# A change to a kernel

A Trainium2 kernel in Tile. Each change is traced through the code before it is run; then its result is given, and at the end why.

## The inputs

From the reference program:

~~~python
D_MODEL = 1024
BATCH = 1
SEQ = 256
DEPTH = 2
N_EVEN = (DEPTH + 1) // 2
N_ODD = DEPTH // 2
EPS = 1e-6
LRU_WIDTH = D_MODEL // 2
LRU_BLOCKS = 8
LRU_BLOCK = LRU_WIDTH // LRU_BLOCKS
CONV_W = 4
LRU_C = 8.0
FOX_HEADS = 8
FOX_HEAD_DIM = (D_MODEL // 2) // FOX_HEADS
FOX_WIDTH = FOX_HEADS * FOX_HEAD_DIM
Q_BLOCK = 128
EVEN_SPLITS = [LRU_WIDTH, 2 * LRU_WIDTH, 2 * LRU_WIDTH + FOX_WIDTH, 2 * LRU_WIDTH + 2 * FOX_WIDTH, 2 * LRU_WIDTH + 3 * FOX_WIDTH]
EVEN_IN = 2 * LRU_WIDTH + 3 * FOX_WIDTH + FOX_HEADS
GLA_HEADS = 4
GLA_DK = (D_MODEL // 2) // GLA_HEADS
GLA_DV = D_MODEL // GLA_HEADS
GLA_RANK = 16
GLA_TAU = 16.0
GLA_CHUNK = 64
GLA_KW = GLA_HEADS * GLA_DK
GLA_VW = GLA_HEADS * GLA_DV
ODD_SPLITS = [GLA_KW, 2 * GLA_KW, 2 * GLA_KW + GLA_VW, 2 * GLA_KW + 2 * GLA_VW]
ODD_IN = 2 * GLA_KW + 2 * GLA_VW + GLA_RANK
D_FF = 2816
N_EXPERTS = 8
TOP_K = 2
D_FF_EXPERT = 3584
kernel_name = "hybrid_rglru_fox_gla_moe"
~~~

The reference program's inputs, by name, type and shape:

~~~text
x: float32 [1, 256, 1024]
norm_mix: float32 [2, 1024]
norm_ffn: float32 [2, 1024]
norm_final: float32 [1024]
ev_w_in: float32 [1, 1024, 2568]
ev_conv_w: float32 [1, 4, 512]
ev_conv_b: float32 [1, 512]
ev_ga_w: float32 [1, 8, 64, 64]
ev_ga_b: float32 [1, 512]
ev_gx_w: float32 [1, 8, 64, 64]
ev_gx_b: float32 [1, 512]
ev_lambda: float32 [1, 512]
ev_f_b: float32 [1, 8]
ev_w_out: float32 [1, 1024, 1024]
ev_ffn_w1: float32 [1, 1024, 2816]
ev_ffn_w3: float32 [1, 1024, 2816]
ev_ffn_w2: float32 [1, 2816, 1024]
od_w_in: float32 [1, 1024, 3088]
od_gate_w2: float32 [1, 16, 512]
od_gate_b: float32 [1, 512]
od_head_norm: float32 [1, 1024]
od_w_out: float32 [1, 1024, 1024]
od_router: float32 [1, 1024, 8]
od_exp_w1: float32 [1, 8, 1024, 3584]
od_exp_w3: float32 [1, 8, 1024, 3584]
od_exp_w2: float32 [1, 8, 3584, 1024]
~~~

## The kernel

This version passes the check below. Parts that the changes do not touch are left out, as marked.

~~~python
from contextlib import ExitStack, contextmanager
import concourse.bass as bass
import concourse.tile as tile
from concourse import mybir
F32 = mybir.dt.float32
F32R = mybir.dt.float32r
BF16 = mybir.dt.bfloat16
U32 = mybir.dt.uint32
I32 = mybir.dt.int32
AF = mybir.ActivationFunctionType
ALU = mybir.AluOpType
AX = mybir.AxisListType
P = 128
T = 256
NB = T // P
D = 1024
KD = D // P
# ... lines 18 to 23 left out
E8 = 8
FE = 3584
NC_E = FE // 512
HALF = E8 // 2
STEPS = [(e + s, c) for e in range(HALF) for c in range(NC_E) for s in (0, HALF)]
RAW = 3
FINE = 4
WARM = 4, 2
CUTS = 2
RAW_ORDER = "raw", "x0", "x1", "raw", "raw"
TOK_SUBS = 2
# ... lines 35 to 42 left out
def _build(ctx, tc, nc, a, out, dump, stop):
    V, S, G, PE, SP = nc.vector, nc.scalar, nc.gpsimd, nc.tensor, nc.sync
# ... lines 45 to 47 left out
    const = ctx.enter_context(pool("const"))
# ... lines 49 to 51 left out
    wsp = ctx.enter_context(pool("wsp", 1, "right"))
    spare = pool("wspare", 1, "right")
    wsq = ctx.enter_context(spare)
# ... lines 55 to 74 left out
    def load(src, name, cuts=1, between=None):
# ... lines 76 to 79 left out
        t = wraw[tag != "raw"].tile([P, 4096], F32, tag=tag, name=name)
# ... lines 81 to 88 left out
    def loose(ins):
        return ins
    def half_steps(raw, name, n=2, cuts=1):
        r, steps = [], []
        for i in range(n):
            q = slot[0] % slot[1]
            hl = (wsp, wsq)[q == 3].tile([P, 2, 2048], F32R, tag=f"w{q}", name=f"{name}s{i}")
            slot[0] += 1
            h, l = hl[:, 0, :], hl[:, 1, :]
            part = raw[:, i * 2048:(i + 1) * 2048]
# ... lines 99 to 104 left out
    def halves(raw, name, n=2, cuts=1, each=loose):
# ... lines 106 to 109 left out
    def split(dh, dl, src, each=loose, copy=S.copy):
        h = each(copy(dh, src))
        each(V.tensor_sub(dl, src, dh.bitcast(F32)))
        return h
    def mm3(ps, st, mv, first, last, each=None):
# ... lines 115 to 122 left out
    gnp = ctx.enter_context(pool("gnp"))
    def gain(i, q=S):
        g = gnp.tile([P, D], F32, tag="gn", name=f"gn{i}")
        q.dma_start(g, a["gn"][i:i + 1, :].to_broadcast([P, D]))
        return g
    g0 = gnp.tile([1, D], F32, tag="gn", name="gn0")
# ... lines 129 to 133 left out
    ident = cm[:, CM_ID:CM_ID + P]
    onesb = const.tile([P, P], BF16, name="onesb")
    tw = const.tile([P, 2, 64], F32, tag="tw", name="tw")
    triub = tw[:, 0].bitcast(BF16)
    wr = tw[:, 1].rearrange("p (k e) -> p k e", k=KD)
    mh = const.tile([P, 1], F32, name="mh")
    V.memset(mh, -0.5)
    def rstd_of(ss, n, name, scale, r=None, each=loose):
        v = sm.tile([P, n], F32, tag="rv", name=f"{name}v")
        each(V.tensor_scalar(v, ss, scale, EPS, op0=ALU.mult, op1=ALU.add))
# ... lines 144 to 148 left out
    def norm_stat(x, name, each=loose):
        xn = nrm.tile([P, D], F32, tag="xn", name=f"{name}n")
        ss = sm.tile([P, 1], F32, tag="ss", name=f"{name}s")
        each(S.activation(xn, x, AF.Square, accum_out=ss))
        return xn, rstd_of(ss, 1, name, 1.0 / D, None, each)
    def norm_half(xn, x, r, g, half, each=loose):
# ... lines 155 to 158 left out
        V.scalar_tensor_tensor(xn, x, r, g, op0=ALU.mult, op1=ALU.mult)
# ... lines 160 to 171 left out
    def proj_S(ws, xT, evac, name, mid=None, each=None):
        for hf in range(2):
            H, L = ws[hf]
            H = H.rearrange("p (k c) -> p k c", k=KD)
            L = L.rearrange("p (k c) -> p k c", k=KD)
# ... lines 177 to 185 left out
    def proj_M(ws, xT, evac, name):
        for b in range(NB):
            c = slice(b * P, (b + 1) * P)
            for i, w in enumerate(ws):
                ps = pj(f"{name}{b}{i}")
                for k in range(KD):
                    H, L = (t.rearrange("p (k c) -> p k c", c=512)[:, k % 4, :] for t in w[k // 4])
                    mm3(ps, (xT[0][:, k, c], xT[1][:, k, c]), (H, L), k == 0, k == KD - 1)
                evac(b, i, ps)
    def proj_K(w, yT, k0, name):
        for b in range(NB):
            c = slice(b * P, (b + 1) * P)
            for half in range(2):
                ps = pj(f"{name}{b}{half}")
                for k in range(4):
                    H, L = (t.rearrange("p (k c) -> p k c", c=D)[:, k % 2, half * 512:half * 512 + 512] for t in w[k // 2])
# ... lines 202 to 206 left out
    def log1p_exp_neg_abs(o, z, e, u, each=loose):
        each(S.activation(e, z, AF.Abs))
        each(S.activation(e, e, AF.Exp, scale=-1.0))
        V.tensor_scalar(u, e, 1.0, None, op0=ALU.add)
        V.scalar_tensor_tensor(e, u, 1.0, e, op0=ALU.subtract, op1=ALU.subtract)
        each(S.activation(o, u, AF.Ln))
        each(S.activation(u, o, AF.Exp, scale=-1.0))
# ... lines 214 to 217 left out
    with banks(a=2, b=2, c=2):
# ... lines 219 to 233 left out
        pin = tc.keep_in_program_order
# ... lines 235 to 247 left out
        with pool("ev") as ev:
# ... lines 249 to 254 left out
            NR = 80
# ... lines 256 to 280 left out
            part = ev.tile([NR, T], BF16, name="part")
# ... lines 282 to 335 left out
            st = ev.tile([P, 4, 3 + T], F32, tag="xr", name="st")[:, :, :T]
# ... lines 337 to 359 left out
            hl = qv
# ... lines 361 to 388 left out
            def turned(b, hp, p):
# ... lines 390 to 406 left out
            def out_part(w, yT, b, half, ps, ks):
                c = slice(b * P, (b + 1) * P)
                for k in ks:
                    H, L = (t.rearrange("p (k c) -> p k c", c=D)[:, k % 2, half * 512:half * 512 + 512] for t in w[k // 2])
                    mm3(ps, (yT[0][:, k, c], yT[1][:, k, c]), (H, L), k == 0, k == 3, pin)
            todo = [(b, hp) for b in range(NB) for hp in range(4)]
# ... lines 413 to 415 left out
            f130, more = half_steps(load(a["ffn13"][0], "f130"), "f130", cuts=2)
# ... lines 417 to 479 left out
    with banks(a=2, b=4):
        gains = gains1
        xT = fT
        with pool("fn", 2) as fn:
            acc = {(b, half): pb(f"fy{b}{half}") for b in range(NB) for half in range(2)}
            def down(s, hid, w2, b, halfs=range(2), each=None):
                H, L = (t.rearrange("p (k c) -> p k c", c=D) for t in w2)
# ... lines 487 to 491 left out
            def up_tok(s, w, hid, b, mid=None):
                c = slice(b * P, b * P + P)
                ps = pa(f"pu{s}{b}")
                for hf in range(2):
                    H, L = (t.rearrange("p (k c) -> p k c", k=KD) for t in w[hf])
# ... lines 497 to 510 left out
            def new_hid(s):
                return tuple(fn.tile([P, 2, T], F32R, tag=f"h{i}", name=f"hid{i}{s}", bufs=3) for i in range(2))
            ws, hids, w2s = {}, {}, {}
            def get_w(s, each=loose):
                ws[s] = f130 if s == 0 else halves(load(a["ffn13"][s], f"f13{s}"), f"f13{s}", each=each)
                hids[s] = new_hid(s)
            def get_w2(s):
                n = min(2, NSUB - s)
                for i, w in enumerate(halves(load(a["ffn2"][s // 2][:, :n * 2048], f"f2{s}"), f"f2{s}", n)):
# ... lines 520 to 523 left out
            split(*steps[0], pin)
            xn, r = norm_stat(res[:, 1, :], "n11", pin)
            pin(V.scalar_tensor_tensor(xn, res[:, 1, :], r, gains, op0=ALU.mult, op1=ALU.mult))
            split(*steps[1], pin)
            rests = [up_tok(0, ws[0], hids[0], 0)]
            def turn():
                rests.pop(0)()
            rests.append(up_tok(1, ws[1], hids[1], 0, lambda: to_T(xn, xT, 1, "n11", each=pin)))
            for s in range(2):
                rests.append(up_tok(s, ws[s], hids[s], 1, turn))
            turn()
            todo = list(range(TOK_SUBS))
            for s in range(TOK_SUBS, NSUB):
                get_w(s)
                hs = fn.tile([P, 2, T], F32, tag="hs", name=f"hs{s}")
                def up(hf, ps, hs=hs, hid=hids[s]):
                    if hf == 0:
                        S.activation(hs, ps, AF.Silu)
                    else:
                        V.tensor_mul(hs, hs, ps)
                        split(hid[0], hid[1], hs)
                proj_S(ws[s], xT, up, f"pf{s}", turn if rests else None)
                while todo and todo[0] < NSUB - LAST_SUBS and (len(todo) > 1 or s > TOK_SUBS):
                    d = todo.pop(0)
# ... lines 548 to 553 left out
                todo.append(s)
            for d in todo:
# ... lines 556 to 562 left out
            for b in range(NB):
                for i, d in enumerate(todo):
                    for half in range(2):
                        down(d, hids[d], w2s[d], b, (half,), pin)
                        if d == todo[-1]:
                            pin(resid(b, half, acc[b, half]))
                    if not b and i == 0:
                        split(*o_steps[0], pin)
                    if b and i == 0:
                        pin(V.scalar_tensor_tensor(xn, res[:, 0, :], r, gains2, op0=ALU.mult, op1=ALU.mult))
                        split(*o_steps[1], pin)
                    if b and i == 1:
                        to_T(xn, oT, 0, "n20", each=pin)
                        pin(S.copy(o_steps[2][0], o_steps[2][2]))
# ... lines 577 to 582 left out
    pin = tc.keep_in_program_order
    xT = oT
    def high(step):
        pin(S.copy(step[0], step[2]))
    def low(step):
        pin(V.tensor_sub(step[1], step[2], step[0].bitcast(F32)))
    def mov(w, b, ps, ks=range(KD)):
        c = slice(b * P, (b + 1) * P)
        for k in ks:
            H, L = (t.rearrange("p (k c) -> p k c", c=512)[:, k % 4, :] for t in w[k // 4])
            mm3(ps, (xT[0][:, k, c], xT[1][:, k, c]), (H, L), k == 0, k == KD - 1, pin)
    with pool("od") as od:
# ... lines 595 to 606 left out
        junk = od.tile([P, T], BF16, name="gjunk")
# ... lines 608 to 619 left out
        def value(b, i, ps):
            return pin(S.copy(v[:, b, i * 512:i * 512 + 512], ps))
        low(o_steps[2])
        ps = pj("pov00")
        mov(ov0, 0, ps)
        pin(V.scalar_tensor_tensor(xn, res[:, 1, :], r, gains2, op0=ALU.mult, op1=ALU.mult))
        split(*o_steps[3], pin)
        split(wls[0], wls[1], wl, pin)
        value(0, 0, ps)
        ps = pj("pov01")
# ... lines 630 to 632 left out
        last = value(0, 1, ps)
        with tc.issue_after(last.ins):
# ... lines 635 to 639 left out
        ps = pj("pov10")
# ... lines 641 to 648 left out
        for hp in range(2):
            pz = pb(f"pz{hp}")
            for s in range(2):
                h = 2 * hp + s
                pin(PE.matmul(pz[:, s * T:(s + 1) * T], gw2[:, h * P:(h + 1) * P], lr, start=True, stop=True))
# ... lines 654 to 658 left out
        pin(S.activation(t1, t1, AF.Exp, scale=-1.0))
        pin(V.tensor_scalar(t2, t1, 1.0, None, op0=ALU.add))
        pin(V.scalar_tensor_tensor(t1, t2, 1.0, t1, op0=ALU.subtract, op1=ALU.subtract))
        value(1, 0, ps)
        split(*steps[1], pin)
        pin(S.activation(bc, t2, AF.Ln))
        pin(S.activation(t2, bc, AF.Exp, scale=-1.0))
        ps = pj("pov11")
# ... lines 667 to 669 left out
        split(*q_steps[0], pin)
        pin(V.scalar_tensor_tensor(z, z, 0.0, bc, op0=ALU.min, op1=ALU.subtract))
        for h in range(GH):
            pin(V.tensor_tensor_scan(bc[:, h, :], keep, z[:, h, :], 0.0, op0=ALU.mult, op1=ALU.add))
# ... lines 674 to 681 left out
        pin(S.activation(eb, bc, AF.Exp, scale=tau))
        pin(S.activation(en, bc, AF.Exp, scale=-tau))
        pin(S.activation(el, z, AF.Exp, scale=tau))
        low(q_steps[1])
        def swish(b, half, ps):
            c = slice(half * 512, half * 512 + 512)
            pin(S.activation(sg[:, b, c], ps, AF.Silu))
# ... lines 689 to 697 left out
        def put_q(hf, ps):
            o = slice(2 * hf, 2 * hf + 2)
            pin(V.scalar_tensor_tensor(qd[:, o, :], ps, float(P) ** -0.5, eb[:, o, :], op0=ALU.mult, op1=ALU.mult))
            if hf == 0:
                for step in k_steps:
                    split(*step, pin)
            split(*g_steps[hf], pin)
        def put_k(hf, ps):
            o = slice(2 * hf, 2 * hf + 2)
            pin(V.tensor_mul(ki[:, o, :], en[:, o, :], ps))
            pin(V.tensor_mul(ks[:, o, :], el[:, o, :], ps))
            split(*o0_steps[hf], pin)
# ... lines 710 to 713 left out
        def inner(b):
            ps = pt_(f"pks{b}")
            c = slice(b * P, b * P + P)
            for h in range(GH):
                pin(PE.transpose(ps[:, h * P:(h + 1) * P], ks[:, h, c], ident))
            pin(S.copy(kst[:, b], ps.rearrange("p (h c) -> p h c", h=GH)))
            ps = pt_(f"psc{b}")
            for h in range(GH):
                pin(PE.matmul(ps[:, h * P:(h + 1) * P], ki[:, h, c], qd[:, h, c], start=True, stop=True))
            pin(V.copy_predicated(sT[:, b], gmask.unsqueeze(1).to_broadcast([P, GH, P]),
                                  ps.rearrange("p (h c) -> p h c", h=GH)))
        st = [t4("st0", "bc"), t4("st1", "el"), t4("st2")]
        def states(n):
            r, b = slice(GC * (n % 2), GC * (n % 2) + GC), n // 2
            for h in range(GH):
                ps = (pb, pt_)[h % 2](f"pst{h}{n}")
                pin(PE.matmul(ps[:, :T], kst[r, b, h, :], v[r, b, h * T:(h + 1) * T], start=True, stop=True))
                if n == 0:
                    pin(S.copy(st[0][:, h, :], ps[:, :T]))
                else:
                    pin(V.scalar_tensor_tensor(st[n][:, h, :], st[n - 1][:, h, :], eb[:, h, n * GC + GC - 1:n * GC + GC],
                                               ps[:, :T], op0=ALU.mult, op1=ALU.add))
        yT = pairT(act, "gT", "xT")
        def heads(b):
            pss = []
            for hp in range(2):
                ps = pj(f"pgo{b}{hp}")
                pss.append(ps)
                for s in range(2):
# ... lines 743 to 745 left out
                    if b:
                        pin(PE.matmul(q, sT[:, b, h, :], vh, start=True, stop=False))
                    for i in range(2):
                        n = 2 * b + i
                        c = slice(GC * i, GC * i + GC)
                        if not b:
                            pin(PE.matmul(q[c, :], sT[:, b, h, c], vh, start=True, stop=n == 0))
                        if n:
                            pin(PE.matmul(q[c, :], qd[:, h, n * GC:n * GC + GC], st[n - 1][:, h, :], start=False, stop=True))
                for s in range(2):
                    pin(S.activation(junk, ps[:, s * T:(s + 1) * T], AF.Square, accum_out=gss[:, b, 2 * hp + s:2 * hp + s + 1]))
            return pss
        def head_norm(b, pss, r):
            o = sg[:, b, :]
            for h in range(GH):
                c = slice(h * T, h * T + T)
                pin(V.scalar_tensor_tensor(o[:, c], pss[h // 2][:, (h % 2) * T:(h % 2) * T + T], r[:, h:h + 1],
                                           o[:, c], op0=ALU.mult, op1=ALU.mult))
# ... lines 764 to 766 left out
        pin(V.tensor_mul(wr, wr, pc[:, PC_G3:PC_G3 + KD].unsqueeze(2).to_broadcast([P, KD, E8])))
# ... lines 768 to 795 left out
        def out_part(i, w, b, half, ks=range(4)):
            if (b, half) not in acc:
                acc[b, half] = pj(f"poo{b}{half}")
            c = slice(b * P, b * P + P)
            for k in ks:
                H, L = (t.rearrange("p (k c) -> p k c", c=D)[:, k % 2, half * 512:half * 512 + 512] for t in w[k // 2])
                mm3(acc[b, half], (yT[0][:, 4 * i + k, c], yT[1][:, 4 * i + k, c]), (H, L),
                    i == 0 and k == 0, i == 1 and k == 3, pin)
        for half in range(2):
            out_part(0, oo0, 0, half)
        to_T(sg[:, 1, :], yT, 1, "go1", each=pin)
    gains = gain(3)
    mo = ctx.enter_context(pool("mo"))
    xs = mo.tile([P, NB, D], F32, name="xs")
    gates = mo.tile([P, NB, E8], F32, name="gates")
    pos = mo.tile([P, NB, E8], F32, name="pos")
    cnt = mo.tile([1, E8 + 1], I32, name="cnt")
    iota = cm[:, CM_IOTA:CM_IOTA + P]
    iota8 = cm[:, CM_I8:CM_I8 + 8]
    sel = mo.tile([P, NB, E8], BF16, name="sel")
    mx = mo.tile([P, NB, 8], F32, name="mx8")
    oh = mo.tile([P, NB, 2, E8], F32, name="oh8")
# ... lines 818 to 824 stand in the diff
    def onehots(e, off, name, pp=None, blocks=range(NB), each=loose, twice=False):
        if pp is None:
            pp = home(e).tile([P, NB, P], F32, tag="pp", name=f"{name}pp")
        for b in blocks:
            if off:
                each(V.tensor_scalar(pp[:, b, :], iota, float(off), pos[:, b, e:e + 1], op0=ALU.add, op1=ALU.is_equal))
            elif twice:
                each(V.tensor_scalar(pp[:, b, 0:64], iota[:, 0:64], pos[:, b, e:e + 1], None, op0=ALU.is_equal))
                each(V.tensor_scalar(pp[:, b, 64:], iota[:, 64:], back[:, e:e + 1], pos[:, b, e:e + 1],
                                     op0=ALU.add, op1=ALU.is_equal))
            else:
                each(V.tensor_scalar(pp[:, b, :], iota, pos[:, b, e:e + 1], None, op0=ALU.is_equal))
        return pp
    def slots(pp, e, name, each=loose):
        pt = home(e).tile([P, T], F32R, tag="pt", name=f"{name}pt")
        ps = pt_(f"{name}p")
        for b in range(NB):
            each(PE.transpose(ps[:, b * P:(b + 1) * P], pp[:, b, :], ident))
        for b in range(NB):
            each(PE.matmul(ps[:, T:T + E8], pp[:, b, :], gates[:, b, :], start=b == 0, stop=b == NB - 1))
        each(S.copy(pt, ps[:, :T]))
        gs = sm.tile([P, 1], F32, tag=f"gs{e // HALF}", name=f"{name}s")
        each(V.tensor_copy(gs, ps[:, T + e:T + e + 1]))
        return gs, pt
    def gather(pp, blocks, pss):
        for b in blocks:
            for j in range(KD // 4):
                for q in range(4):
# ... lines 853 to 863 stand in the diff
        def out_done(b, half):
            c = slice(half * 512, half * 512 + 512)
            pin(resid(b, half, acc[b, half]))
            pin(S.activation(ex.tile([P, 512], BF16, tag="pt", name=f"n3j{b}{half}"), res[:, b, c], AF.Square,
                             accum_out=s3[:, b, half:half + 1]))
        def out_gain(b, half):
            c = slice(half * 512, half * 512 + 512)
            pin(V.tensor_mul(xs[:, b, c], res[:, b, c], gains[:, c]))
        def out_scale(b):
            ss = sm.tile([P, 1], F32, tag="ss", name=f"n3s{b}")
            pin(V.tensor_add(ss, s3[:, b, 0:1], s3[:, b, 1:2]))
            rstd_of(ss, 1, f"n3{b}", 1.0 / D, rs3[:, b:b + 1])
            return pin(S.activation(xs[:, b, :], xs[:, b, :], AF.Copy, scale=rs3[:, b:b + 1]))
        def route_T(b, j):
            ps = pt_(f"n3t{b}{j}")
            for q in range(4):
                k = 4 * j + q
                pin(PE.transpose(ps[:, q * P:(q + 1) * P], res[:, b, k * P:(k + 1) * P], ident))
            mT[b, j] = (nrm if j else ex).tile([P, 4, P], F32, tag="xn" if j else "hid", name=f"mT{b}{j}")
            pin(S.copy(mT[b, j], ps.rearrange("p (q t) -> p q t", q=4)))
        def logits(b, j):
            if j == 0:
                plg[b] = pb(f"plg{b}")
            for k in range(4 * j, 4 * j + 4):
                pin(PE.matmul(plg[b][:, :E8], mT[b, j][:, k % 4, :], wr[:, k, :], start=k == 0, stop=k == KD - 1))
        def top2(b):
            lg = plg[b][:, :E8]
# ... lines 891 to 893 left out
            pin(V.tensor_tensor(oh[:, b], iota8.unsqueeze(1).to_broadcast([P, 2, E8]),
                                mi[:, 0:2].unsqueeze(2).to_broadcast([P, 2, E8]), op=ALU.is_equal))
            pin(V.tensor_add(sel[:, b, :], oh[:, b, 0, :], oh[:, b, 1, :]))
        def count(b):
            ps = pb(f"pcs{b}")
            if b:
                pin(PE.matmul(ps[:, :E8], onesb, sel[:, 0, :], start=True, stop=False))
            pin(PE.matmul(ps[:, :E8], triub, sel[:, b, :], start=b == 0, stop=True))
            pin(V.tensor_mul(pos[:, b, :], ps[:, :E8], sel[:, b, :]))
            return onehots(0, 0, "oh0", pp, (b,), pin)
        def fill(n):
            for _ in range(n):
                pin(next(g0))
# ... lines 907 to 909 left out
        m000, steps = half_steps(load(a["moe"][0, 0, 0], "m000"), "m000", cuts=2)
        first = [m000]
        for half in range(2):
# ... lines 913 to 915 left out
        for half in range(2):
# ... lines 917 to 924 left out
        for half in range(2):
# ... lines 926 to 935 left out
        pss = [pj(f"ga0{j}") for j in range(2)]
        g0 = gather(pp, range(NB), pss)
        count(0)
# ... lines 939 to 942 left out
        fill(2)
        route_T(1, 1)
        out_gain(1, 1)
        logits(1, 0)
        fill(2)
        logits(1, 1)
        scaled = out_scale(1)
        low(steps[2])
        top2(1)
        fill(4)
        count(1)
        low(steps[3])
# ... lines 955 to 961 stand in the diff
    if stop == 3:
        return done()
    wraw.append(ctx.enter_context(pool("wrawx", 1, "right")))
    wraw[1].tile([P, 4096], F32, tag="x0", name="x0")
# ... lines 966 to 972 stand in the diff
            pin(PE.matmul(ps[:, :E8], onesb, sel[:, b, :], start=b == 0, stop=b == NB - 1))
        return ps
    def route_rest(ps):
        cf = sm.tile([1, E8 + 1], F32, tag="cf", name="cf")
# ... lines 977 to 992 stand in the diff
            pin(V.tensor_scalar(w[:, 0:2], mx[:, b, 0:2], mx[:, b, 0:1], rs3[:, b:b + 1], op0=ALU.subtract, op1=ALU.mult))
            pin(S.activation(w[:, 0:2], w[:, 0:2], AF.Exp, accum_out=w[:, 2:3]))
            pin(V.reciprocal(w[:, 3:4], w[:, 2:3]))
            pin(V.tensor_scalar(w[:, 0:2], w[:, 0:2], w[:, 3:4], None, op0=ALU.mult))
            pin(V.tensor_scalar(gates[:, b, :], oh[:, b, 0, :], w[:, 0:1], None, op0=ALU.mult))
            pin(V.scalar_tensor_tensor(gates[:, b, :], oh[:, b, 1, :], w[:, 1:2], gates[:, b, :], op0=ALU.mult,
                                       op1=ALU.add))
        dump("gates", gates)
    def gated(gs, py, half, name, each=loose):
        y2 = (more if half else nrm).tile([P, 2, 512], F32R, tag="xn", name=f"{name}y{half}")
        yh, yl = y2[:, 0, :], y2[:, 1, :]
        each(S.activation(yh, py[half], AF.Copy, scale=gs))
        each(V.scalar_tensor_tensor(yl, py[half], gs, yh.bitcast(F32), op0=ALU.mult, op1=ALU.subtract))
        return yh, yl
    def scatter(pt, y2, half, name, each=loose):
        pss = [pt_(f"{name}{b}{half}") for b in range(NB)]
        for b in range(NB):
            for i in range(2):
                each(PE.matmul(pss[b], pt[:, b * P:(b + 1) * P], y2[i], start=i == 0, stop=i == 1))
        return lambda: [each(resid(b, half, pss[b])) for b in range(NB)]
    def combine(gs, pt, py, name):
        for half in range(2):
            scatter(pt, gated(gs, py, half, name), half, name)()
    def hidden_T(hs, name, each):
        ps = pt_(f"{name}t")
# ... lines 1018 to 1056 stand in the diff
            each(S.activation(hid, res[:, b, c], AF.Square, accum_out=fs[b][:, half:half + 1]))
            if not half:
                G.tensor_tensor(fins[1][:, b, :], res[:, b, c], fins[0][:, c], op=ALU.mult)
    def final_out():
        each = pin
        y = gnp.tile([P, NB, 512], F32, tag="gn", name="y")
        rs = []
        for b in range(NB):
            ss = sm.tile([P, 1], F32, tag="ss", name=f"nf{b}")
            each(V.tensor_add(ss, fs[b][:, 0:1], fs[b][:, 1:2]))
            rs.append(rstd_of(ss, 1, f"nf{b}", 1.0 / D))
        for b in range(NB):
            rg = fins[1]
            S.activation(rg[:, b, :], rg[:, b, :], AF.Copy, scale=rs[b])
            each(V.scalar_tensor_tensor(y[:, b, :], res[:, b, 512:], rs[b], fins[0][:, 512:], op0=ALU.mult, op1=ALU.mult))
            SP.dma_start(out[b * P:(b + 1) * P, 0:512], rg[:, b, :])
            SP.dma_start(out[b * P:(b + 1) * P, 512:], y[:, b, :])
    N = len(STEPS)
    order = []
    for n in range(N + 1):
        if n < N:
            order += [(n, r) for r in range(4)]
        if n:
            order += [(n, r) for r in (4, 5)]
    after, then = {}, {}
    def at(where, n, r, f, first=False):
        if n == 0:
            r = min(r, 3)
        if n == N and r < 4:
            n, r = N - 1, 5
        k = where.setdefault((n, r), [])
        k.insert(0 if first else len(k), f)
    def weights(i):
        n, r = order[i]
        e, c = STEPS[n if r < 4 else n - 1]
        half = r % 2
        cuts = CUTS if n >= N - FINE else 1
        if not half:
            raws[0] = load(a["moe"][e, c, r // 2], f"m{r // 2}{e}{c}", cuts)
        q = slot[0] % slot[1]
# ... lines 1097 to 1139 stand in the diff
            def gates_of():
                pts[e] = slots(pps[e], e, f"sl{e}", pin)
            at(then, n, 0, hots)
            at(after, n, 5, gates_of)
        if c == NC_E - 1:
            def add(half):
                adds[e, half]()
            def weighted(half):
                y2s[e, half] = gated(pts[e][0], py, half, f"cb{e}", pin)
            def spread(half):
                adds[e, half] = scatter(pts[e][1], y2s[e, half], half, f"cb{e}", pin)
            if n < N - 1:
                at(then, n + 1, 4, lambda: weighted(0))
                at(after, n + 1, 5, lambda: spread(0))
                at(then, n + 1, 5, lambda: add(0))
                at(then, n + 1, 5, lambda: weighted(1))
                w = (n + 2, 3) if n + 2 < N else (N, 4)
                at(after, *w, lambda: spread(1))
                at(then, *w, lambda: add(1))
            else:
                def fin_load():
                    fs[:] = [sm.tile([P, 2], F32, tag="fs", name=f"fs{b}") for b in range(NB)]
                    fin = act.tile([P, 2, D], F32, tag="xTh", name="fin")
                    fins[:] = fin[:, 0, :], fin[:, 1, :].rearrange("p (b c) -> p b c", b=NB)
                    S.dma_start(fins[0], a["gn"][4:5, :].to_broadcast([P, D]))
                at(then, n, 0, fin_load)
                at(then, n + 1, 4, lambda: weighted(0))
                at(then, n + 1, 5, lambda: add(0))
                at(then, n + 1, 5, lambda: weighted(1))
                at(then, n + 1, 5, lambda: final_part(0, pin))
                at(then, n + 1, 5, lambda: spread(1))
                at(then, n + 1, 5, lambda: add(1))
                middle[:] = [lambda: spread(0)]
    def tokens(e, n0, r0, rs):
        def hots():
            pps[e] = onehots(e, 0, f"oh{e}", each=pin)
        def take(j):
            if not j:
                xes[e] = expert_in(e)
            pss[j] = pt_(f"ga{e}{j}")
            for b in range(NB):
                for q in range(4):
                    k = slice((4 * j + q) * P, (4 * j + q) * P + P)
                    pin(PE.matmul(pss[j][:, q * P:(q + 1) * P], xs[:, b, k], pps[e][:, b, :],
                                  start=b == 0 and q == 0, stop=b == NB - 1 and q == 3))
# ... lines 1185 to 1191 stand in the diff
        if n == 0:
            tokens(HALF, 0, 0, ((0, 1), (0, 2)))
            at(then, 0, 1, route_gates)
        elif c == NC_E - 1 and HALF <= e < E8 - 1:
# ... lines 1196 to 1225 stand in the diff
    final_out()
    over = nc.values_load(cnt[0:1, E8:E8 + 1], min_val=0, max_val=T)
    with tc.If(over > P):
        for e in range(E8):
            pp = onehots(e, P, f"voh{e}")
            g = slots(pp, e, f"vsl{e}")
            xy = act.tile([P, 2, D], F32, tag="xTl", name=f"vx{e}")
            xg = xy[:, 0, :].rearrange("p (k s) -> p k s", k=KD)
            pss = [pa(f"vga{e}{j}") for j in range(2)]
            for _ in gather(pp, range(NB), pss):
                pass
            for j in range(2):
                V.tensor_copy(xg[:, 4 * j:4 * j + 4, :], pss[j].rearrange("p (q s) -> p q s", q=4))
            ya = xy[:, 1, :]
            V.memset(ya, 0.0)
            with tc.For_i(0, NC_E, 1) as c:
                ph = []
                for i in range(2):
                    w = load(a["moe"][e, bass.ds(c, 1), i][0], f"vm{i}{e}").rearrange("p (k c) -> p k c", c=512)
                    ps = pa(f"vph{i}{e}")
                    for k in range(KD):
                        PE.matmul(ps, xg[:, k, :], w[:, k, :], start=k == 0, stop=k == KD - 1)
                    ph.append(ps)
                hs = hid
                S.activation(hs, ph[0], AF.Silu)
                V.tensor_mul(hs, hs, ph[1])
                pt4 = pb(f"vt{e}")
                for q in range(4):
                    PE.transpose(pt4[:, q * P:(q + 1) * P], hs[:, q * P:(q + 1) * P], ident)
                hT = gnp.tile([P, 512], F32, tag="gn", name=f"vhT{e}")
                V.tensor_copy(hT, pt4)
                w = load(a["moe"][e, bass.ds(c, 1), 2][0], f"vm2{e}").rearrange("p (h k c) -> p h k c", h=2, k=4)
                for half in range(2):
                    o = slice(half * 512, half * 512 + 512)
                    ps = pb(f"vpy{e}{half}")
                    for k in range(4):
                        PE.matmul(ps, hT[:, k * P:(k + 1) * P], w[:, half, k, :], start=k == 0, stop=k == 3)
                    V.tensor_add(ya[:, o], ya[:, o], ps)
            combine(*g, [ya[:, 0:512], ya[:, 512:]], f"vcb{e}")
        for half in range(2):
# ... lines 1266 to 1279 left out
def pack(x, norm_mix, norm_ffn, norm_final, ev_w_in, ev_conv_w, ev_conv_b, ev_ga_w, ev_ga_b, ev_gx_w, ev_gx_b,
# ... lines 1281 to 1286 left out
    xr, yr, q, k, v, fl = (w[:, s] for s in (slice(0, 512), slice(512, 1024), slice(1024, 1536), slice(1536, 2048),
                                             slice(2048, 2560), slice(2560, 2568)))
# ... lines 1289 to 1291 left out
    for i, g in enumerate((ev_ga_w[0], ev_gx_w[0])):
        for n in range(8):
            s = slice(64 * (n % 2), 64 * (n % 2) + 64)
# ... lines 1295 to 1299 left out
    for at, vec in ((PC_CONVB, ev_conv_b), (PC_GAB, ev_ga_b), (PC_GXB, ev_gx_b), (PC_LAM, ev_lambda),
                    (PC_GATEB, od_gate_b)):
        pc[:, at:at + 4] = _cols(vec[0])
# ... lines 1303 to 1310 left out
    r["gn"] = np.stack([norm_mix[0], norm_ffn[0], norm_mix[1], norm_ffn[1], norm_final, od_head_norm[0]])
# ... lines 1312 to 1331 left out
    r["odr"] = np.ascontiguousarray(od_router[0].reshape(KD, P, E8).transpose(1, 0, 2))
    moe = np.empty((E8, NC_E, 3, P, 4096), f)
    for i, w in enumerate((od_exp_w1[0], od_exp_w3[0])):
        moe[:, :, i].reshape(E8, NC_E, P, KD, 512)[:] = w.reshape(E8, KD, P, NC_E, 512).transpose(0, 3, 2, 1, 4)
    moe[:, :, 2].reshape(E8, NC_E, P, 2, 4, 512)[:] = od_exp_w2[0].reshape(E8, NC_E, 4, P, 2, 512).transpose(0, 1, 3, 4, 2, 5)
    r["moe"] = moe
    return r
def kernel(**inputs):
# ... lines 1340 to 1344 left out
    for name, v in pack(**{k: np.asarray(v) for k, v in inputs.items()}).items():
        v = np.ascontiguousarray(v)
        arrays["in_" + name] = v
        aps[name] = nc.dram_tensor("in_" + name, v.shape, mybir.dt.from_np(v.dtype), kind="ExternalInput").ap()
    out = nc.dram_tensor("out_0", (1, T, D), F32, kind="ExternalOutput").ap()
# ... lines 1350 to 1353 left out
~~~

## The check

Each version is built for the chip and then run in the instruction-level simulator with its race detector on. The run must end, and the outputs must be finite and agree with the reference within bounds. A version can fail by a data race, a semaphore race, a deadlock, NaN or inf, wrong values, a read of memory that it has not written, or a refusal by the build. The simulator fills memory that was never written with NaN and refuses most reads of bytes that still belong to an earlier tile. Tile gives a tile its slot at its first write; tiles of one tag take their slots in the order in which the code first writes them, while other ready work may be reordered; a deadlock over slots is found when the kernel is built.

## Change 1, to the kernel above

~~~diff
--- before.py
+++ after.py
@@ -818,7 +818,6 @@
     rs3 = mo.tile([P, NB], F32, name="rs3")
     ex = ctx.enter_context(pool("ex"))
     flags = {}
-    few = mo.tile([P, E8], F32, name="few")
     back = mo.tile([P, E8], F32, name="back")
     def home(e):
         return ex if e < HALF else more
@@ -853,11 +852,11 @@
                     c = slice((4 * j + q) * P, (4 * j + q) * P + P)
                     yield PE.matmul(pss[j][:, q * P:(q + 1) * P], xs[:, b, c], pp[:, b, :],
                                     start=b == 0 and q == 0, stop=b == NB - 1 and q == 3)
-    def gathered(j, ps, xe, each=loose):
-        k = slice(4 * j, 4 * j + 4)
-        return split(xe[:, k, :, 0], xe[:, k, :, 1], ps.rearrange("p (q s) -> p q s", q=4), each)
     def expert_in(e):
-        return act.tile([P, KD, P, 2], F32R, tag=("xTh", "xTl")[e // HALF], name=f"xe{e}")
+        return (act.tile([P, KD, 2, P], F32R, tag=("xTh", "xTl")[e // HALF], name=f"xe{e}"),
+                more.tile([P, KD, 64], F32, tag=f"xf{e // HALF}", name=f"xf{e}") if either(e) else None)
+    def either(e):
+        return e > 0
     if True:
         mT = {}
         s3 = sm.tile([P, NB, 2], F32, tag="w2", name="s3")
@@ -955,7 +954,8 @@
         xe = expert_in(0)
         for j in range(2):
             fill(4)
-            gathered(j, pss[j], xe, pin)
+            k = slice(4 * j, 4 * j + 4)
+            split(xe[0][:, k, 0], xe[0][:, k, 1], pss[j].rearrange("p (q s) -> p q s", q=4), pin)
         xes = {0: xe}
         dump("h3", res); dump("pos", pos)
     stage.__exit__(None, None, None)
@@ -966,7 +966,27 @@
     more = ctx.enter_context(pool("more", 1, "right"))
     ctx.enter_context(banks(b=4, a=2))
     hid = ex.tile([P, 512], F32, tag="hid", name="hid")
-    moved = []
+    junk = mo.tile([P, 2], F32, name="junk")
+    kinds = {S: mybir.EngineType.Activation, V: mybir.EngineType.DVE, PE: mybir.EngineType.PE}
+    def one_of(e, q, many, few):
+        if not either(e):
+            return many()
+        with tc.issue_after(next(i for i in reversed(nc.cur_bb.bb.instructions) if i.engine == kinds[q])):
+            with tc.If(flags[e][q] > 64) as cmp:
+                many()
+            with cmp.Else():
+                few()
+    def nothing(q, n=1):
+        for _ in range(n):
+            if q is S:
+                pin(S.copy(junk[:, 0:1], mh))
+            else:
+                pin(V.memset(junk[:, 1:2], 0.0))
+    def pair(e, dh, dl, src, raw, part, at=(slice(None),)):
+        one_of(e, S, lambda: [pin(S.copy(dh[:, c], src[:, c])) for c in at],
+               lambda: pin(S.copy(raw, part)) if raw is not None else nothing(S, len(at)))
+        one_of(e, V, lambda: [pin(V.tensor_sub(dl[:, c], src[:, c], dh[:, c].bitcast(F32))) for c in at],
+               lambda: nothing(V, len(at)))
     def route_counts():
         ps = pt_("pcnt")
         for b in range(NB):
@@ -977,16 +997,14 @@
         pin(V.tensor_copy(cf[:, :E8], ps[0:1, :E8]))
         pin(V.tensor_reduce(cf[:, E8:], cf[:, :E8], axis=AX.X, op=ALU.max))
         pin(V.tensor_copy(cnt, cf))
-        pin(V.tensor_scalar(few, ps[:, :E8], 64.5, None, op0=ALU.is_lt))
-        pin(V.tensor_scalar(back, few, -64.0, None, op0=ALU.mult))
-        shift = const.tile([P, P], F32R, tag="tw", name="shift")
-        pin(V.memset(shift.bitcast(F32), 0.0))
-        pin(V.tensor_copy(shift[:, 0::2], ident[:, 1::2]))
-        moved.append(shift)
-    def route_flags():
-        for e in range(1, E8):
-            flags[e] = nc.values_load(cnt[0:1, e:e + 1], engines=(mybir.EngineType.PE,), min_val=0, max_val=T,
-                                      skip_runtime_bounds_check_because="a count of T tokens")
+        pin(V.tensor_scalar(back, ps[:, :E8], 64.5, -64.0, op0=ALU.is_lt, op1=ALU.mult))
+    def route_flags(e):
+        for q, kind in kinds.items():
+            last = next(i for i in reversed(nc.cur_bb.bb.instructions) if i.engine == kind)
+            with tc.issue_after(last):
+                flags.setdefault(e, {})[q] = nc.values_load(
+                    cnt[0:1, e:e + 1], engines=(kind,), min_val=0, max_val=T,
+                    skip_runtime_bounds_check_because="a count of T tokens")
     def route_gates():
         for b in range(NB):
             w = sm.tile([P, 4], F32, tag="w2", name=f"w2{b}")
@@ -1018,39 +1036,39 @@
         for q in range(4):
             each(PE.transpose(ps[:, q * P:(q + 1) * P], hs[:, q * P:(q + 1) * P], ident))
         return ps
-    def hidden(ps, name, each):
-        hT = gnp.tile([P, 4, 2, P], F32R, tag="gn", name=name)
-        split(hT[:, :, 0], hT[:, :, 1], ps.rearrange("p (q s) -> p q s", q=4), each)
-        return hT
-    def either(e, c):
-        return e > 0 and (e, c) != (HALF, 0)
-    def products(e, c, todo):
-        todo = [todo[i:i + 4] for i in range(0, len(todo), 4)]
-        def three():
-            for four in todo:
-                for ps, t, w, first, _ in four:
-                    for i in range(2):
-                        pin(PE.matmul(ps, t[i], w[0], start=first and i == 0, stop=False))
-                for ps, t, w, _, last in four:
-                    pin(PE.matmul(ps, t[0], w[1], start=False, stop=last))
-        if not either(e, c):
-            return three()
-        with tc.issue_after(next(i for i in reversed(nc.cur_bb.bb.instructions) if i.engine == mybir.EngineType.PE)):
-            with tc.If(flags[e] > 64) as cmp:
-                three()
-            with cmp.Else():
-                for four in todo:
-                    for ps, t, w, first, _ in four:
-                        pin(PE.matmul(ps, t[2], w[0], start=first, stop=False))
-                    for ps, t, w, _, last in four:
-                        for h in (slice(0, 256), slice(256, 512)):
-                            pin(PE.matmul(ps[:, h], t[2], w[1][:, h], start=False, stop=last and h.start > 0))
-    def tok_k(xe, k):
-        return xe[:, k, :, 0], xe[:, k, :, 1], xe[:, k, 0:64, :].rearrange("p s x -> p (s x)")
-    def hid_k(hT, k):
-        return hT[:, k, 0], hT[:, k, 1], hT[:, k].rearrange("p x s -> p (x s)")[:, 0::2]
-    def fold(r, ps):
-        pin(PE.matmul(ps, moved[0], r, start=False, stop=True, skip_group_check=True))
+    def hidden(e, ps, name, last):
+        if last:
+            q = len(order) % 4
+            hT = (wsp, wsq)[q == 3].tile([P, 2, 2048], F32R, tag=f"w{q}", name=name)[:, 0, 0:1024]
+        else:
+            hT = gnp.tile([P, 1024], F32R, tag="gn", name=name)
+        hT = hT.rearrange("p (k x s) -> p k x s", k=4, x=2)
+        hf = more.tile([P, 4, P], F32, tag="hf", name=f"{name}f") if either(e) else None
+        v = ps.rearrange("p (q s) -> p q s", q=4)
+        pair(e, hT[:, :, 0], hT[:, :, 1], v, hf, v)
+        return hT, hf
+    def gathered(e, j, ps, xe):
+        k = slice(4 * j, 4 * j + 4)
+        v = ps.rearrange("p (q s) -> p q s", q=4)
+        pair(e, xe[0][:, k, 0], xe[0][:, k, 1], v, xe[1][:, k], v[:, :, 0:64])
+    def products(e, todo):
+        def whole():
+            for ps, t, _, w, first, _ in todo:
+                for i in range(2):
+                    pin(PE.matmul(ps, t[:, i], w[0], start=first and i == 0, stop=False))
+            for ps, t, _, w, _, last in todo:
+                pin(PE.matmul(ps, t[:, 0], w[1], start=False, stop=last))
+        def tiles():
+            for i, (ps, _, st, w, first, last) in enumerate(todo):
+                cuts = ((1, 1), (2, 1), (1, 2), (2, 2))[i] if todo[0][4] else (1 + i % 2, 2 - i % 2)
+                for x in range(2):
+                    for s in range(2):
+                        if x < cuts[s]:
+                            m = 256 // cuts[s]
+                            c = slice(256 * s + m * x, 256 * s + m * x + m)
+                            pin(PE.matmul(ps[64 * s:64 * s + 64, c], st, w[2][:, c], start=first, stop=last,
+                                          skip_group_check=True))
+        one_of(e, PE, whole, tiles)
     def final_part(half, each=loose):
         c = slice(half * 512, half * 512 + 512)
         for b in range(NB):
@@ -1097,43 +1115,42 @@
         slot[0] += 1
         hl = (wsp, wsq)[q == 3].tile([P, 2, 2048], F32R, tag=f"w{q}", name=f"m{r // 2}{e}{c}s{half}")
         m = 2048 // cuts
-        for k in range(cuts):
-            k = slice(k * m, k * m + m)
-            split(hl[:, 0, k], hl[:, 1, k], raws[0][:, half * 2048:half * 2048 + 2048][:, k], pin)
-        return hl[:, 0, :], hl[:, 1, :]
+        raw = raws[0][:, half * 2048:half * 2048 + 2048]
+        pair(e, hl[:, 0, :], hl[:, 1, :], raw, None, None, [slice(k * m, k * m + m) for k in range(cuts)])
+        return hl[:, 0, :], hl[:, 1, :], raw
     raws = [None]
-    phs, corrs, tps, hTs, pps, pss, pts, y2s, adds = {}, {}, {}, {}, {}, {}, {}, {}, {}
+    phs, tps, hTs, pps, pss, pts, y2s, adds = {}, {}, {}, {}, {}, {}, {}, {}
     pys = [[pb(f"py{s}{half}") for half in range(2)] for s in range(2)]
     def plan(n, e, c):
-        folded = either(e, c)
         py = pys[e // HALF]
-        def corr(i):
-            corrs[i] = more.tile([P, 512], F32R, tag=f"c{i}", name=f"corr{i}{e}{c}")
-            pin(S.activation(corrs[i], phs[n][i], AF.Copy, scale=few[:, e:e + 1]))
+        def parts(e, q, f):
+            c = [slice(0, 256), slice(256, 512)]
+            r = [slice(0, 64), slice(64, P)]
+            one_of(e, q, lambda: [pin(f((slice(None), c[i]))) for i in range(2)],
+                   lambda: [pin(f((r[i], c[i]))) for i in range(2)])
         def silu():
-            pin(S.activation(hid, phs[n][0], AF.Silu))
+            if either(e):
+                parts(e, S, lambda x: S.activation(hid[x], phs[n][0][x], AF.Silu))
+            else:
+                pin(S.activation(hid, phs[n][0], AF.Silu))
         def mul():
-            pin(V.tensor_mul(hid, hid, phs[n][1]))
+            if either(e):
+                parts(e, V, lambda x: V.tensor_mul(hid[x], hid[x], phs[n][1][x]))
+            else:
+                pin(V.tensor_mul(hid, hid, phs[n][1]))
         def turn():
             tps[n] = hidden_T(hid, f"hT{e}{c}", pin)
         def turned():
-            hTs[n] = hidden(tps[n], f"hT{e}{c}", pin)
-        if folded:
-            at(then, n, 1, lambda: corr(0))
-            at(after, n, 2, lambda: fold(corrs[0], phs[n][0]))
-            at(then, n, 2, silu)
-            at(then, n, 3, lambda: corr(1))
-            at(after, n, 4, lambda: fold(corrs[1], phs[n][1]))
-            at(then, n, 4, mul, n == N - 1)
-        else:
-            at(then, n, 1, silu)
-            at(then, n, 3, mul)
-        if n < N - 1:
-            at(after, n + 1, 1, turn)
-            at(then, n + 1, 1, turned)
-        else:
-            at(after, n, 5, turn, True)
-            at(after, n, 5, turned)
+            hTs[n] = hidden(e, tps[n], f"hT{e}{c}", n == N - 1)
+        at(then, n, 1, silu)
+        at(then, n, 3, mul)
+        w = (n + 1, 0) if n < N - 1 else (n, 4)
+        at(after, *w, turn)
+        at(then, *w, turned)
+        if either(e) and c == 0:
+            at(then, n, 1, lambda: [pin(V.memset(py[half], 0.0)) for half in range(2)])
+        if c == 4 and e % HALF < HALF - 1 or n == 0:
+            at(then, n, 0, lambda: route_flags((e + 1) if n else HALF))
         if c == 3:
             def hots():
                 pps[e] = onehots(e, 0, f"os{e}", each=pin, twice=e > 0)
@@ -1185,7 +1202,7 @@
         at(then, n0, r0, hots)
         for j, r in enumerate(rs):
             at(after, *r, lambda j=j: take(j))
-            at(then, *r, lambda j=j: gathered(j, pss[j], xes[e], pin))
+            at(then, *r, lambda j=j: gathered(e, j, pss[j], xes[e]))
     fs, fins, middle = [], [], []
     for n, (e, c) in enumerate(STEPS):
         plan(n, e, c)
@@ -1196,30 +1213,31 @@
             tokens(e + 1 - HALF, n - 1, 4, ((n, 2), (n, 4)))
             tokens(e + 1, n, 4, ((n + 1, 2), (n + 1, 4)))
     cps = []
-    at(after, 1, 0, lambda: cps.append(route_counts()))
-    at(then, 1, 0, lambda: route_rest(cps[0]))
-    at(after, 1, 5, route_flags)
-    ready = [w for piece in first for w in piece]
+    at(after, 0, 0, lambda: cps.append(route_counts()))
+    at(then, 0, 0, lambda: route_rest(cps[0]), True)
+    ready = [(*w, None) for piece in first for w in piece]
     for i, (n, r) in enumerate(order):
         while len(ready) < (i + 4 if i + 4 < len(order) else len(order) - (i < len(order) - 2)):
             ready.append(weights(len(ready)))
         e, c = STEPS[n if r < 4 else n - 1]
-        H, L = (t.rearrange("p (k c) -> p k c", c=512) for t in ready[i])
+        w = [t and t.rearrange("p (k c) -> p k c", c=512) for t in ready[i]]
         half = r % 2
         if r < 4:
             if not half:
                 phs.setdefault(n, []).append(pa(f"ph{r // 2}{e}{c}"))
-            todo = [(phs[n][r // 2], tok_k(xes[e], 4 * half + k), (H[:, k, :], L[:, k, :]), half + k == 0, half + k == 4)
-                    for k in range(4)]
+            t = xes[e]
+            todo = [(phs[n][r // 2], t[0][:, 4 * half + k], t[1][:, 4 * half + k] if either(e) else None,
+                     [x and x[:, k, :] for x in w], half + k == 0, half + k == 4) for k in range(4)]
         else:
-            todo = [(pys[e // HALF][half], hid_k(hTs[n - 1], k), (H[:, k, :], L[:, k, :]), c == 0 and k == 0,
-                     c == NC_E - 1 and k == 3) for k in range(4)]
+            t = hTs[n - 1]
+            todo = [(pys[e // HALF][half], t[0][:, k], t[1][:, k, 64 * (k // 2):64 * (k // 2) + 64] if either(e) else None,
+                     [x and x[:, k, :] for x in w], c == 0 and k == 0, c == NC_E - 1 and k == 3) for k in range(4)]
         if middle and i == len(order) - 1:
-            products(e, c, todo[:3])
+            products(e, todo[:3])
             middle[0]()
-            products(e, c, todo[3:])
+            products(e, todo[3:])
         else:
-            products(e, c, todo)
+            products(e, todo)
         for f in after.get((n, r), []) + then.get((n, r), []):
             f()
     final_part(1, pin)
~~~

### Trace

1. Hunks in order.
 - Tile `few` goes.
 - `expert_in` returns a pair: `xe` `[P, KD, 2, P]` F32R (act `xTh`/`xTl`), and `xf` `[P, KD, 64]` F32 in `more` for e > 0.
 - Expert 0's split is inlined.
 - New: `junk`, `kinds`, `one_of` (If/Else on ACT, DVE or PE), `nothing`, `pair`.
 - `route_rest` computes `back` in one instruction and drops `shift`. `route_flags(e)` loads a count on three engines.
 - `hidden` gains `hf` (`more`, tag `hf`) and, for the last step, a `w{q}` slot. `products` gets a column-tiled fp32 branch.
 - `weights` returns the raw slice as well. `plan` drops the folds, moves `turn`/`turned`, memsets `py` and schedules flags.
 - The main loop builds the new `todo` tuples.

2. Expert 0 comes first. Is `more` used before it exists? `expert_in(0)` runs earlier than `more = ctx.enter_context(...)`, but the conditional `if either(e) else None` skips it for e = 0. `split(xe[0][:, k, 0], xe[0][:, k, 1], ...)` has `[P, 4, P]` on every operand. Closed by `return e > 0`.

3. Flags: is `flags[4]` present at its first use? At i=0 the loop requests ready indices up to 3, all of step 0 (e=0), so `pair` takes `many()` directly. After products 0 the list runs `route_counts`, then `route_rest` (placed with `True`, so first in `then`), then `route_flags(HALF)`. Weight index 4 is requested at i=1. For later experts, c == 4 of e loads e+1, while the gather and the first weights come around c == 6. Each needed flag precedes its use.

4. Instruction counts of the two branches.
 - `whole` issues 8 + 4 = 12 matmuls for four entries.
 - `tiles` with a first entry issues 2+3+3+4 = 12, otherwise 3 × 4 = 12.
 - The split at the end gives 9 against 9 and 3 against 3.
 - `pair` gives `len(at)` on both sides, or 1 against 1 for a real copy. `parts` gives 2 against 2.
 So a branch cannot leave an engine's number of issued instructions different.

5. Tiled matmul, entry 0, cuts (1,1): s=0 writes partitions 0–63, columns 0:256; s=1 writes 64–127, columns 256:512. Does the second start clear the first's bits? The Trainium skill's PSUM page limits the clear to the bank on the quadrants written: 0,1 and then 2,3. They are disjoint. Later entries cut 256 columns into two 128s without start and add to set bits. All row positions are 0, so different row tiles do not meet in a bank. Stationary operands are F32 `[P, 64]` and moving operands F32 raw slices in SBUF, which are legal.

6. The unwritten PSUM quarters. `silu` and `mul` in the few branch read only the two diagonal quarters of `ph`. For `py`, `gated` reads everything. At c == 0, `V.memset(py[half], 0.0)` runs at `then (n, 1)`, before the first down product at (n+1, 4). The previous expert's `weighted(1)` lies at (n_prev+1, 5), one step before. A start clears bits, not data, so the off-diagonal zeros survive. Closed.

7. The unwritten quarters of `hid`. The transpose reads all of it. Step 0 is expert 0 and writes the whole `hid`; step 1 leaves finite old data off the diagonal. The result column for a token comes from that token's row only. `t[1][:, k, 64 * (k // 2):...]` takes rows 0–63 of `hid` for k = 0,1 and rows 64–127 for k = 2,3, which are the written quarters. Values agree. The doubled one-hot from `back` covers both rows, and zeros in the other half make the scatter sum right.

8. Raw tiles now stay live until the matmul. Five slots follow from `RAW_ORDER`. At loop i, weights reach index i+3; the raw for index j needs the one for j−10 to be free, and that was consumed at or before i−6. The exact selector in lines 76–79 is left out, but the count is ample.

9. Weight slots: index i+3 shares `w{q}` with i−1 if `slot[1]` is 4. The reader of i−1 is traced before the new first write. The first write is now inside an If for e > 0, but in traced order its slot is already released.

10. `xf` and `xe`: the new expert's first write comes at (n, 2) or (n+1, 2); the old one's last up product is at r = 3 of the step before. Again the release precedes the first write.

11. Hidden tiles, ordinary step n: `turned` runs at `then (n+1, 0)`. The previous `hf` was read at (n, 4) and (n, 5), both earlier. One slot is enough there.

12. Hidden tiles, last step. N = 56 and the order ends (55,0..3), (55,4), (55,5), (56,4), (56,5). The line `w = (n + 1, 0) if n < N - 1 else (n, 4)` puts `turned` of step 55 just after products (55,4). Products (55,5) still use `hTs[n - 1]` = step 54.
 - For `hT` the change makes room: `q = len(order) % 4` = 336 % 4 = 0, slot `w0`, freed by index 332 if order index 0 began at `w0` (the starting count is left out).
 - For `hf` the line is `more.tile([P, 4, P], F32, tag="hf", ...)` regardless of `last`, and `more` is `pool("more", 1, "right")`: one slot. Steps 54 (e=3) and 55 (e=7) both satisfy `either`.

13. Does that second `hf` close a cycle? Its first write is `S.copy(raw, part)` in the Else of an ACT If traced after (55,4). The slot is held by step 54's `hf`, whose last readers are the PE few-branch matmuls of (55,5), traced later and in another If. An If is scheduled as one unit that outside instructions cannot enter. If the ACT unit is taken in traced order, its inner first write needs a release that can come only from the later PE unit, which cannot be interleaved. Were the PE unit allowed to go first, only a delay would follow: its matmuls need index 333 and step 54's hidden tile, neither of which depends on the new copy. Nothing printed forces the PE unit first: each unit has an edge only to the last instruction of its own engine, and `pin`'s body is elsewhere. This stays open and points to a deadlock over slots.

14. Space: `xf` adds 2 × 2 KiB and `hf` 2 KiB; the two `corr` tiles of 2 KiB each and `few` go. Growth is about 2 KiB, and the total cannot be formed.

15. Remaining operands: `back` uses is_lt then mult on one PSUM input, legal. `junk` and `mh` are SBUF tiles, and `mh` is written at the start. PE few-branch reads of raw, `xf` and `hf` all have a writer under the same flag value.

16. Weighing: the numerics, PSUM bits and branch counts hold. The one traced violation of slot order is the single-slot `hf` at the last step, left behind when its twin `hT` was moved to a spare slot. It would be met at build, before any value. The forecast is a deadlock over slots, with a sizeable chance that the scheduler runs the PE unit first and the version passes.

Verdict before the run: it deadlocks (chance of passing: 45 in 100).

### Result

The version passed the check. It also gave the right result on a Trainium2 chip.

## Why change 1 passed

A near version read memory that it had not written, or went out of bounds:

~~~text
RuntimeError: Attempt to read data for psum tensor ph040_4051 (id: 156) accessed memory that's potentially conflicting with
  - ph000_3901 (line 66, 
~~~

From that version to this one:

~~~diff
--- before.py
+++ after.py
@@ -1124,8 +1124,19 @@
     def plan(n, e, c):
         py = pys[e // HALF]
+        def parts(e, q, f):
+            c = [slice(0, 256), slice(256, 512)]
+            r = [slice(0, 64), slice(64, P)]
+            one_of(e, q, lambda: [pin(f((slice(None), c[i]))) for i in range(2)],
+                   lambda: [pin(f((r[i], c[i]))) for i in range(2)])
         def silu():
-            pin(S.activation(hid, phs[n][0], AF.Silu))
+            if either(e):
+                parts(e, S, lambda x: S.activation(hid[x], phs[n][0][x], AF.Silu))
+            else:
+                pin(S.activation(hid, phs[n][0], AF.Silu))
         def mul():
-            pin(V.tensor_mul(hid, hid, phs[n][1]))
+            if either(e):
+                parts(e, V, lambda x: V.tensor_mul(hid[x], hid[x], phs[n][1][x]))
+            else:
+                pin(V.tensor_mul(hid, hid, phs[n][1]))
         def turn():
             tps[n] = hidden_T(hid, f"hT{e}{c}", pin)
~~~

The easiest place to break is the half-written up-product bank. In the few branch, `tiles` writes `ps[64 * s:64 * s + 64, c]`: partitions 0–63 get columns 0:256 and partitions 64–127 get columns 256:512. The other two quarters of that `ph` tile are never written under its name.

`parts` makes the readers fit. Its Else passes `(r[i], c[i])`, so `silu` and `mul` read exactly the two written quarters; with more than 64 tokens it reads whole halves, which `whole` has filled.

The near version's `S.activation(hid, phs[n][0], AF.Silu)` reads all 512 columns of all partitions. The message names `ph040` (expert 4, chunk 0) against `ph000`. With `banks(b=4, a=2)`, `ph000` and `ph100` fill the two `a` banks and `ph040` takes the first back. The pair fits `ph000`'s bytes still standing in the unwritten quarters. The deciding rule is the checker's: most reads of bytes that still belong to an earlier tile are refused, this `S.activation`'s among them.

`py` is read whole, but `V.memset(py[half], 0.0)` at `c == 0` writes it first, and the Trainium skill's PSUM page says a start clears bits, not data, only in the quadrants written. `hid` was written whole at step 0.

The trace in hindsight. Step 13 left a suspicion open and step 16 turned it into the forecast. The one-slot `hf` is real: step 55's copy is traced after (55,4), while (55,5) still reads step 54's `hf` through `t = hTs[n - 1]`. What was assumed is that the ACT unit must be placed before the PE unit because it is traced first.

A deadlock needs a dependency back. Step 13 itself found none: the (55,5) matmuls need index 333 and step 54's hidden tile, not the new copy. In `one_of`, `tc.issue_after(...)` ties each If only to the last instruction of its own engine `kinds[q]`, and other ready work may be reordered, so the PE unit can go first and free the slot. The build's success agrees; the schedule itself is not printed.

Step 6 named the right place, that only the diagonal quarters of `ph` are read, though without stating that the other quarters belong to an earlier tile. The counts in steps 4, 12 and 14 hold.

To carry over. When a branch writes only part of a reused PSUM tile, check that every reader in that branch covers only the written part or that the tile is cleared first; before forecasting a slot deadlock, show that the holder's last reader really depends on the waiting write.
